# A change to a kernel

A Trainium2 kernel in Tile for eight cores. Each change is traced through the code before it is run; then its result is given, and at the end why.

## The inputs

From the reference program:

~~~python
D_MODEL = 1024
BATCH = 1
SEQ = 256
DEPTH = 2
D_FF = 2816
NORM_EPS = 1e-6
HY_WIDTH = D_MODEL // 4
HY_ORDER = 2
HY_SHORT = 3
HY_BANDS = 16
HY_EMB = 1 + 2 * HY_BANDS
HY_FILTER_HIDDEN = 64
HY_FAST_DECAY_PCT = 0.3
HY_SLOW_DECAY_PCT = 1.5
HY_DECAY_TARGET = 1e-2
HY_DECAY_SHIFT = 0.0
HY_IN = (HY_ORDER + 1) * HY_WIDTH
MLA_HEADS = 4
MLA_QK_NOPE = 128
MLA_QK_ROPE = 64
MLA_V_HEAD = 128
MLA_Q_LORA = D_MODEL // 4
MLA_KV_LORA = D_MODEL // 8
MLA_WIDTH = MLA_HEADS * MLA_V_HEAD
ROPE_BASE = 10000.0
Q_BLOCK = 128
GLA_HEADS = 4
GLA_WIDTH = D_MODEL // 4
GLA_KEY = GLA_WIDTH // 2
GLA_DK = GLA_KEY // GLA_HEADS
GLA_DV = GLA_WIDTH // GLA_HEADS
GLA_GATE_RANK = 16
GLA_GATE_NORM = 16.0
GLA_CHUNK = 64
MIX_WIDTH = HY_WIDTH + MLA_WIDTH + GLA_WIDTH
IN_SPLITS = (HY_IN, MLA_Q_LORA, MLA_KV_LORA, MLA_QK_ROPE, GLA_KEY, GLA_KEY, GLA_WIDTH, GLA_GATE_RANK, GLA_GATE_RANK, GLA_WIDTH)
IN_WIDTH = sum(IN_SPLITS)
kernel_name = 'hybrid_hyena_mla_gla_macaron_encoder'
~~~

The reference program's inputs, by name, type and shape, before any split over the cores:

~~~text
x: bfloat16 [1, 256, 1024]
ffn1_norm: bfloat16 [2, 1024]
ffn1_w_gate: bfloat16 [2, 1024, 2816]
ffn1_w_up: bfloat16 [2, 1024, 2816]
ffn1_w_down: bfloat16 [2, 2816, 1024]
mix_norm: bfloat16 [2, 1024]
w_in: bfloat16 [2, 1024, 2016]
hy_conv_w: bfloat16 [2, 3, 768]
hy_conv_b: bfloat16 [2, 768]
hy_filt_w1: bfloat16 [2, 33, 64]
hy_filt_b1: bfloat16 [2, 64]
hy_filt_freq1: bfloat16 [2, 64]
hy_filt_w2: bfloat16 [2, 64, 64]
hy_filt_b2: bfloat16 [2, 64]
hy_filt_freq2: bfloat16 [2, 64]
hy_filt_w3: bfloat16 [2, 64, 1024]
hy_skip: bfloat16 [2, 2, 256]
hy_out_norm: bfloat16 [2, 256]
mla_q_norm: bfloat16 [2, 256]
mla_w_uq: bfloat16 [2, 256, 768]
mla_kv_norm: bfloat16 [2, 128]
mla_w_ukv: bfloat16 [2, 128, 1024]
mla_out_norm: bfloat16 [2, 512]
gla_w_gate_fwd: bfloat16 [2, 16, 128]
gla_b_gate_fwd: bfloat16 [2, 128]
gla_w_gate_bwd: bfloat16 [2, 16, 128]
gla_b_gate_bwd: bfloat16 [2, 128]
gla_head_norm: bfloat16 [2, 64]
w_out: bfloat16 [2, 1024, 1024]
ffn2_norm: bfloat16 [2, 1024]
ffn2_w_gate: bfloat16 [2, 1024, 2816]
ffn2_w_up: bfloat16 [2, 1024, 2816]
ffn2_w_down: bfloat16 [2, 2816, 1024]
final_norm: bfloat16 [1024]
~~~

## The kernel

This version passes the check below. Parts that the changes do not touch are left out, as marked.

~~~python
import math
import numpy as np
import ml_dtypes
import concourse.bass as bass
from concourse import mybir
BF = mybir.dt.bfloat16
F32 = mybir.dt.float32
H16 = mybir.dt.float16
A = mybir.AluOpType
AF = mybir.ActivationFunctionType
AX = mybir.AxisListType
RG = [list(range(8))]
EPS = 1e-6
ALL8 = ("core_a", "core_b", "hbm")
LNEXP = "natural_log_exp_and_others"
SILU = "silu_and_others"
S = 256
TWO = {"XG", "ST", "xs", "xg", "g1", "s1", "u1", "sq", "st", "Rb", "h0", "h1", "h2"}
CH = ((0, 128), (128, 128), (256, 96))
def input_shard_spec():
    return {
        "ffn1_w_gate": (None, None, ALL8),
        "ffn1_w_up": (None, None, ALL8),
        "ffn1_w_down": (None, None, ALL8),
        "ffn2_w_gate": (None, None, ALL8),
        "ffn2_w_up": (None, None, ALL8),
        "ffn2_w_down": (None, None, ALL8),
        "w_out": (None, None, ALL8),
        "mla_w_uq": (None, None, ("core_a", "core_b")),
        "mla_w_ukv": (None, None, ("core_a", "core_b")),
    }
def _consts():
# ... lines 33 to 38 left out
    F = np.concatenate([fa, fb], 1)
    tile_rows = lambda m: m.reshape(-1, 128, m.shape[1]).transpose(1, 0, 2).reshape(128, -1)
    s = np.arange(256)
    TF = (s[:, None] <= s[None, :]) / 16.0
    TB = (s[:, None] >= s[None, :]) / 16.0
# ... lines 44 to 56 left out
    alt_row[0] = alt
    cb = np.concatenate([np.eye(128), tri], 1)
    cs = np.concatenate([gs, sel.reshape(24, -1), alt_row], 1)
    BIG = 30000.0
# ... lines 61 to 69 left out
    for T in range(2):
# ... lines 71 to 81 left out
        X = slice(128 * (1 - T), 128 * (1 - T) + 128)
        for d in range(2):
# ... lines 84 to 87 left out
            if d == 0:
                nq[d, 1, O1] = 0
                nk[d, 1, K0] = 0
            else:
                nq[d, 1, O0] = 0
                nk[d, 1, K1] = 0
# ... lines 94 to 97 left out
        for d in range(2):
            for g in range(4):
                rc[:, d, g] = (TF if d == 0 else TB)[:, refs[d][g]]
        rc = rc.reshape(2, 128, 2, 4).transpose(1, 0, 2, 3)
        cn.append(np.concatenate([nq.transpose(1, 0, 2).reshape(4, 256), nk.transpose(1, 0, 2).reshape(4, 512)], 1))
# ... lines 103 to 113 left out
    wp = win.reshape(2, 128, 8, 32).transpose(2, 1, 0, 3).reshape(8, 128, 64)
    b16 = ml_dtypes.bfloat16
    f32 = np.float32
    return (
        cb.astype(f32).astype(b16),
        tile_rows(F).astype(np.float16),
        cs.astype(f32).astype(b16),
# ... lines 121 to 126 left out
def kernel(tc, ins, outs):
    nc = tc.nc
    V, AC, PE, PL = nc.vector, nc.scalar, nc.tensor, nc.gpsimd
    pid = nc.partition_id()
    T = pid & 1
    hd = nc.s_assert_within(pid >> 1, 0, 3)
    cb_d, fm_d, cs_d, ct_d, cn_d, cf_d, z_d, w_d = [
        nc.inline_tensor(a, name="cst_" + n) for a, n in zip(_consts(), ("b", "m", "s", "t", "n", "f", "z", "w"))
    ]
    issued = []
    FH = {}
    def ld(**kw):
        issued.append(nc.sync.dma_start(**kw))
        return issued[-1]
# ... lines 141 to 147 left out
    ):
        def ps(dt=F32):
            return pp.tile([128, 512 if dt == F32 else 1024], dt, name="ps", tag="ps")
        def at(shape, dt, name, **kw):
            kw.setdefault("bufs", 2 if name in TWO else 1)
            return ap.tile(shape, dt, name=name, tag=name, **kw)
        xt = wp.tile([128, 2, 1024], BF, name="xt")
        for t in range(2):
            (ld, ld2)[t](out=xt[:, t, :], in_=ins["x"][0, t * 128 : t * 128 + 128, :])
        xo = wp.tile([128, 2, 128], BF, name="xo")
        cb = wp.tile([128, 896], BF, name="cb")
        ld2(out=cb[:, 0:128], in_=cb_d[:, 0:128])
        ident = cb[:, 0:128]
        Fm = wp.tile([128, 2, 512], H16, name="Fm")
        Gb = wp.tile([128, 2, 256], H16, name="Gb")
        cs = wp.tile([24, 896], BF, name="cs")
        GS = cs[0:4, 0:128]
        SEL = cs[:, 128:640].rearrange("p (c m) -> p c m", c=4)
        def cum(d, H, c0, n):
            return cb[:, bass.ds(c0 + (256 + 384 * d - 128 * H), n)]
        g0 = wp.tile([128, 8], BF, name="g0")
        ld2(out=g0[:], in_=ins["ffn1_norm"][0].rearrange("(k p) -> p k", p=128))
        ld(out=xo[:], in_=ins["x"][0, :, bass.ds(pid * 128, 128)].rearrange("(t p) d -> p t d", p=128))
        def load_gu(nm, l):
            wg = wp.tile([128, 8, 352], BF, name=f"{nm}g{l}", tag="wg", bufs=2)
            wu = wp.tile([128, 8, 352], BF, name=f"{nm}u{l}", tag="wu", bufs=2)
            for half in range(2):
                k = slice(4 * half, 4 * half + 4)
                r = slice(512 * half, 512 * half + 512)
                ld(out=wg[:, k, :], in_=ins[nm + "_w_gate"][l, r, :].rearrange("(k p) c -> p k c", p=128))
                ld(out=wu[:, k, :], in_=ins[nm + "_w_up"][l, r, :].rearrange("(k p) c -> p k c", p=128))
            return wg, wu
        def load_d(nm, l):
            wd = wp.tile([128, 3, 8, 128], BF, name=f"{nm}d{l}", tag="wd", bufs=2)
            src = ins[nm + "_w_down"][l].rearrange("(R f) c -> f R c", R=8)
            for c, (c0, n) in enumerate(CH):
                ld(out=wd[0:n, c, :, :], in_=src[c0 : c0 + n])
            return wd
        gu = {}
        dn = {}
        mixw = [dict(), dict()]
        own = bass.ds(pid * 128, 128)
        own32 = bass.ds(pid * 32, 32)
        def cols2(nm, name, sl=None, n=128, p0=0):
            v = wp.tile([128, 2], BF, name=name)
            src = ins[nm][:, sl] if sl is not None else ins[nm][:, :]
            ld(out=v[p0 : p0 + n, :], in_=src.rearrange("l p -> p l"))
            for l in range(2):
                mixw[l][name] = v[:, l : l + 1]
        def load_filt():
            w1 = wp.tile([33, 2, 64], BF, name="fw1")
            nc.gpsimd.dma_start(out=w1[:], in_=ins["hy_filt_w1"][:, :, :].rearrange("l a b -> a l b"))
            w2 = wp.tile([128, 64], BF, name="fw2")
            nc.gpsimd.dma_start(out=w2[:], in_=ins["hy_filt_w2"][:, :, :].rearrange("l a b -> (l a) b"))
            bfv = wp.tile([128, 4], BF, name="fb")
            for j, nm in enumerate(("hy_filt_b1", "hy_filt_freq1", "hy_filt_b2", "hy_filt_freq2")):
                nc.gpsimd.dma_start(out=bfv[:, j : j + 1], in_=ins[nm][:, :].rearrange("l a -> (l a)").unsqueeze(1))
            return w1, w2, bfv
        def load_small_a():
            cols2("mix_norm", "mix_g", own)
            cols2("mla_kv_norm", "kv_g")
            qg = wp.tile([128, 2, 2], BF, name="qg")
            ld(out=qg[:], in_=ins["mla_q_norm"][:, :].rearrange("l (k p) -> p l k", p=128))
            wuq = wp.tile([128, 2, 2, 192], BF, name="wuq")
            ld(out=wuq[:].rearrange("p l k c -> p (l k) c"), in_=ins["mla_w_uq"][:, :, :].rearrange("l (k p) c -> p (l k) c", p=128))
            wukv = wp.tile([128, 2, 256], BF, name="wukv")
            ld(out=wukv[:], in_=ins["mla_w_ukv"][:, :, :].rearrange("l p c -> p l c"))
            wz = wp.tile([33, 2, 64], BF, name="wz")
            PL.memset(wz[:], 0.0)
            hsl = bass.ds(hd * 32, 32)
            ld(out=wz[0:16, :, 0:32], in_=ins["gla_w_gate_fwd"][:, :, hsl].rearrange("l a b -> a l b"))
            ld(out=wz[16:32, :, 32:64], in_=ins["gla_w_gate_bwd"][:, :, hsl].rearrange("l a b -> a l b"))
            ld(out=wz[32:33, :, 0:32], in_=ins["gla_b_gate_fwd"][:, hsl].unsqueeze(0))
            ld(out=wz[32:33, :, 32:64], in_=ins["gla_b_gate_bwd"][:, hsl].unsqueeze(0))
            for l in range(2):
                mixw[l].update(q_g=qg[:, l, :], wuq_raw=wuq[:, l], kv=wukv[:, l, :], wz=wz[:, l, :])
        def load_conv():
            cw = wp.tile([96, 2, 3], BF, name="cw")
            cbi = wp.tile([96, 2], BF, name="cbi")
            for j in range(3):
                sl = bass.ds(pid * 32 + j * 256, 32)
                for l in range(2):
                    nc.gpsimd.dma_start(out=cw[32 * j : 32 * j + 32, l, :], in_=ins["hy_conv_w"][l, :, sl].rearrange("a b -> b a"))
                nc.gpsimd.dma_start(out=cbi[32 * j : 32 * j + 32, :], in_=ins["hy_conv_b"][:, sl].rearrange("l b -> b l"))
            for l in range(2):
                mixw[l].update(cw=cw[:, l, :], cb=cbi[:, l : l + 1])
        def load_small_b():
            hg = wp.tile([64, 2], BF, name="hg")
            for j in range(2):
                ld(out=hg[32 * j : 32 * j + 32, :], in_=ins["hy_out_norm"][:, own32].rearrange("l p -> p l"))
            cols2("mla_out_norm", "mo_g", bass.ds(hd * 128, 128))
            cols2("gla_head_norm", "gh_g", None, 64, 64)
            cols2("ffn2_norm", "f2_g", own)
            nx = wp.tile([128, 2], BF, name="nx")
            ld(out=nx[:, 0:1], in_=ins["ffn1_norm"][1, own].unsqueeze(1))
            ld(out=nx[:, 1:2], in_=ins["final_norm"][own].unsqueeze(1))
            for l in range(2):
                mixw[l].update(hy_g=hg[:, l : l + 1], nx_g=nx[:, l : l + 1])
        def mix_cols(l):
            wi = ins["w_in"][l]
            cols = lambda c0, n: wi[:, c0 : c0 + n].rearrange("(k p) c -> p k c", p=128)
            dcols = lambda e, n: wi[:, bass.ds(e, n)].rearrange("(k p) c -> p k c", p=128)
            return cols, dcols
        def load_mix_a(l):
            cols, dcols = mix_cols(l)
            wH = wp.tile([128, 8, 96], BF, name=f"wH{l}")
            for j in range(3):
                ld(out=wH[:, :, 32 * j : 32 * j + 32], in_=dcols(pid * 32 + 256 * j, 32))
            wA = wp.tile([128, 8, 128], BF, name=f"wA{l}")
            V.memset(wA[:, :, 32:64], 0.0)
            ld(out=wA[:, :, 0:32], in_=cols(1728, 32))
            ld(out=wA[:, :, 64:128], in_=dcols(hd * 64 + 1760, 64))
            mixw[l].update(wA=wA, wH=wH)
        def load_mix_b(l):
            wi = ins["w_in"][l]
            wM = wp.tile([128, 8, 512], BF, name=f"wM{l}")
            for j in range(4):
                ld(out=wM[:, 2 * j : 2 * j + 2, 0:448], in_=wi[256 * j : 256 * j + 256, 768:1216].rearrange("(k p) c -> p k c", p=128))
            mixw[l]["wM"] = wM
        def load_mix_c(l):
            cols, dcols = mix_cols(l)
            wQ = wp.tile([128, 8, 128], BF, name=f"wQ{l}")
            wK = wp.tile([128, 8, 128], BF, name=f"wK{l}")
            ld(out=wQ[:, :, 0:32], in_=dcols(hd * 32 + 1216, 32))
            ld(out=wK[:, :, 0:32], in_=dcols(hd * 32 + 1344, 32))
            wV = wp.tile([128, 8, 64], BF, name=f"wV{l}")
            ld(out=wV[:], in_=dcols(hd * 64 + 1472, 64))
            mixw[l].update(wQ=wQ, wK=wK, wV=wV)
        def load_wo(l):
            w = mixw[l]
            wo = ins["w_out"][l]
            woM = wp.tile([128, 4, 128], BF, name=f"woM{l}")
            ld(out=woM[:], in_=wo[256:768, :].rearrange("(h p) c -> p h c", p=128))
            woX = wp.tile([128, 8, 128], BF, name=f"woX{l}")
            for j in range(2):
                ld(out=woX[32 * j : 32 * j + 32, :, :], in_=wo[0:256, :].rearrange("(R p) c -> p R c", p=32))
            ld(out=woX[64:128, 0:4, :], in_=wo[768:1024, :].rearrange("(h p) c -> p h c", p=64))
            w.update(woM=woM, woX=woX)
        fw1, fw2, fbv = load_filt()
        zt = wp.tile([33, 256], F32, name="zt")
        nc.gpsimd.dma_start(out=zt[:], in_=z_d[:, :])
        load_conv()
        gu[0, 1] = load_gu("ffn1", 0)
        fw3 = wp.tile([128, 4, 32], BF, name="fw3")
        for l in range(2):
            ld(out=fw3[64 * l : 64 * l + 64], in_=ins["hy_filt_w3"][l].rearrange("h (j c) -> h j c", j=4)[:, :, own32])
        sk = wp.tile([1, 2, 2, 32], BF, name="sk")
        ld(out=sk[:], in_=ins["hy_skip"][:, :, own32].unsqueeze(0))
        wnd = wp.tile([128, 2, 32], F32, name="wnd")
        ld(out=wnd[:], in_=w_d[bass.ds(pid, 1)].rearrange("a p (h c) -> p (a h) c", h=2))
        dn[0, 1] = load_d("ffn1", 0)
        ld(out=Fm[:].rearrange("p h f -> p (h f)"), in_=fm_d[:, :])
        ld(out=cs[:], in_=cs_d[:, :])
        load_small_a()
        load_mix_a(0)
        load_mix_b(0)
        load_mix_c(0)
        ld(out=cb[:, 128:896], in_=cb_d[:, 128:896])
        ctt = wp.tile([128, 528], BF, name="ctt")
        ld(out=ctt[:], in_=ct_d[bass.ds(T, 1)].rearrange("a p c -> p (a c)"))
        cnt = wp.tile([4, 768], BF, name="cnt")
        ld(out=cnt[:], in_=cn_d[bass.ds(T, 1)].rearrange("a p c -> p (a c)"))
        MK = ctt[:, 0:512]
        RC = ctt[:, 512:528].rearrange("p (h d g) -> p h d g", h=2, d=2)
        NQ = cnt[:, 0:256].rearrange("p (d t) -> p d t", d=2)
        NK = cnt[:, 256:768].rearrange("p (d t) -> p d t", d=2)
        cft = wp.tile([128, 516], H16, name="cft")
        ld(out=cft[:], in_=cf_d[bass.ds(T, 1)].rearrange("a p c -> p (a c)"))
        COSQ, SINQ, CSK, GST = cft[:, 0:128], cft[:, 128:256], cft[:, 256:512], cft[:, 512:516]
        load_small_b()
        def later(gate, f, *a):
            n0 = len(issued)
            r = f(*a)
            dep = mybir.DependencyInfo(mybir.DependencyClass.Sync, mybir.DependencyReason.DATA)
            tc.add_manual_dep(issued[n0].ins, gate.ins.name, dep, reason="load window")
            return r
        g0f = wp.tile([128, 8], F32, name="g0f")
        V.tensor_copy(g0f[:], g0[:])
        zb = wp.tile([128, 512], BF, name="zb")
        V.memset(zb[:], 0.0)
        pwarm = pw.tile([128, 512], F32, name="pwarm")
        def warm(n):
            for _ in range(n):
                PE.matmul(pwarm[:], lhsT=zb[:, 0:128], rhs=zb[:], start=True, stop=True)
        identh = wp.tile([128, 128], H16, name="identh")
        V.tensor_copy(identh[:], ident)
        ones = wp.tile([128, 4], BF, name="ones")
        V.memset(ones[:, 0:1], 1.0)
        V.memset(ones[:, 1:2], 1.0 / 1024)
        V.memset(ones[:, 2:3], 1.0 / 256)
        onesb = wp.tile([128, 3, 128], BF, name="onesb")
# ... lines 339 to 341 left out
        epst = wp.tile([128, 3], F32, name="epst")
# ... lines 343 to 345 left out
        st3 = wp.tile([128, 2, 3], BF, name="st3")
# ... lines 347 to 350 left out
        def rsqrt(out, src, tmp, scale=1.0, bias=None):
            FH["ln"] = AC.activation(tmp, src, AF.Ln, scale=scale, bias=epst[0 : tmp.shape[0], 0:1] if bias is None else bias)
            AC.activation(out, tmp, AF.Exp, scale=-0.5)
        AC.preload_act_table_set(LNEXP)
        ss4 = at([128, 2, 2], F32, "ss4")
        for half in range(2):
            for j in range(2):
                src, acc = xt[:, half, j * 512 : j * 512 + 512], ss4[:, half, j : j + 1]
                junk = ps()
                if j:
                    AC.activation(junk[:], src, AF.Square, accum_out=acc)
                else:
                    V.scalar_tensor_tensor(junk[:], src, 1.0, src, op0=A.mult, op1=A.mult, accum_out=acc)
        ss0 = at([128, 2], F32, "ss0")
# ... lines 365 to 369 left out
        XG = at([128, 8, S], H16, "XG")
        xtn = ap.tile([128, 2, 1024], H16, name="xtn", tag="YG", bufs=1)
# ... lines 372 to 374 left out
        for half in range(2):
            hs = slice(half * 128, half * 128 + 128)
            for kk in range(0, 8, 4):
# ... lines 378 to 380 left out
                if kk == 0:
                    V.tensor_tensor(
                        XG[:, kk : kk + 4, hs],
                        p[:, 0:512].rearrange("p (k t) -> p k t", k=4),
                        g0[:, kk : kk + 4].unsqueeze(2).to_broadcast([128, 4, 128]),
                        op=A.mult,
                    )
                else:
                    for k in range(kk, kk + 4):
                        AC.activation(XG[:, k, hs], p[:, (k - kk) * 128 : (k - kk) * 128 + 128], AF.Copy, scale=g0f[:, k : k + 1])
        xs = at([128, S], F32, "xs")
        p = ps(BF)
        for half in range(2):
            PE.transpose(p[:, half * 128 : half * 128 + 128], xo[:, half, :], ident)
        V.tensor_copy(xs[:], p[:, 0:256])
        def make_rb(pM, scale):
            tmp = at([128, S], F32, "lnM")
            Rb = at([128, S], F32, "Rb")
            rsqrt(Rb[:], pM[:, 0:S], tmp[:], scale=scale)
            return Rb
        def hilo_stat_mm(ST):
            pM = ps()
            PE.matmul(pM[:, 0:S], lhsT=onesb[0:8, 0, :], rhs=ST[:], start=True, stop=True)
            return pM
        def x_exchange(xg, xs, fill=None):
            XG = at([128, 8, S], BF, "XG")
            ST = at([8, S], BF, "ST")
            sq = at([128, S], BF, "sq")
            AC.activation(sq[:], xs[:], AF.Square)
            pst = ps()
            PE.matmul(pst[0:1, 0:S], lhsT=ones[:, 0:1], rhs=sq[:], start=True, stop=True)
            st = at([1, S], BF, "st")
            V.tensor_copy(st[:], pst[0:1, 0:S])
            with tc.collective(replica_groups=RG, shared_outs=[XG[:], ST[:]], sems=2) as cc:
                s0, s1 = cc.sems
                cc.remote_dma_broadcast_einops(XG[:], xg[:], remote_sem=s0, repeat="R p f -> S p R f")
                cc.remote_dma_broadcast_einops(ST[:], st[:], remote_sem=s1, repeat="R p f -> S (R p) f")
                cc.wait_inc(s0, 16, acquire=[XG[:]])
                cc.wait_inc(s1, 16, acquire=[ST[:]])
            if fill is not None:
                fill()
            warm(5)
            return XG, ST
        def ffn(XG, pM, mscale, wgu, wd, xs, gain, fills={}, win=None):
            wg, wu = wgu
            if pM is not None:
                Rb = make_rb(pM, mscale)
                AC.preload_act_table_set(SILU)
                if win is not None:
                    later(FH["ln"], win, 1)
            if "p" in fills:
                fills["p"]()
            HG = at([128, 3, 8, S], BF, "HG", bufs=1)
            hs = []
            for c, (c0, n) in enumerate(CH):
                pg, pu = ps(), ps()
                for k in range(8):
                    PE.matmul(pg[0:n, 0:S], lhsT=wg[:, k, c0 : c0 + n], rhs=XG[:, k, :], start=(k == 0), stop=(k == 7))
                for k in range(8):
                    PE.matmul(pu[0:n, 0:S], lhsT=wu[:, k, c0 : c0 + n], rhs=XG[:, k, :], start=(k == 0), stop=(k == 7))
                s1 = at([128, S], F32, "s1")
                h = at([128, S], BF, f"h{c}")
                if pM is None:
                    AC.activation(s1[0:n, :], pg[0:n, 0:S], AF.Silu)
                    V.tensor_tensor(h[0:n, :], pu[0:n, 0:S], s1[0:n, :], op=A.mult)
                else:
                    g1 = at([128, S], F32, "g1")
                    V.tensor_tensor(g1[0:n, :], pg[0:n, 0:S], Rb[0:n, :], op=A.mult)
                    AC.activation(s1[0:n, :], g1[0:n, :], AF.Silu)
                    u1 = at([128, S], F32, "u1")
                    V.tensor_tensor(u1[0:n, :], s1[0:n, :], Rb[0:n, :], op=A.mult)
                    V.tensor_tensor(h[0:n, :], pu[0:n, 0:S], u1[0:n, :], op=A.mult)
                hs.append(h)
                if c in fills:
                    fills[c]()
            AC.preload_act_table_set(LNEXP)
            pd = ps()
            with tc.collective(replica_groups=RG, shared_outs=[HG[:, 0], HG[:, 1], HG[0:96, 2]], sems=3) as cc:
                for c, (c0, n) in enumerate(CH):
                    cc.remote_dma_broadcast_einops(HG[0:n, c], hs[c][0:n, :], remote_sem=cc.sems[c], repeat="R p f -> S p R f")
                for c, (c0, n) in enumerate(CH):
                    cc.wait_inc(cc.sems[c], 16, acquire=[HG[0:n, c]])
            xgp = at([128, S], F32, "xgp")
            V.tensor_scalar(xgp[:], xs[:], gain[:, 0:1], None, op0=A.mult)
            hg = at([128, 1], F32, "hgain")
            V.tensor_scalar(hg[:], gain[:, 0:1], 0.5, None, op0=A.mult)
            for c, (c0, n) in enumerate(CH):
                if c == 2 and "d1" in fills:
                    fills["d1"]()
                if c:
                    warm(2 if c == 1 else 1)
                for r in range(8):
                    PE.matmul(
                        pd[:, 0:S], lhsT=wd[0:n, c, r, :], rhs=HG[0:n, c, r, :], start=(c == 0 and r == 0), stop=(c == 2 and r == 7)
                    )
            xg = at([128, S], BF, "xg")
            V.scalar_tensor_tensor(xg[:], pd[:, 0:S], hg[:, 0:1], xgp[:], op0=A.mult, op1=A.add)
            xn = at([128, S], F32, "xs")
            V.scalar_tensor_tensor(xn[:], pd[:, 0:S], 0.5, xs[:], op0=A.mult, op1=A.add)
            return xn, xg
        TWO_PI = 2.0 * math.pi
        MAGIC = 12582912.0
        def sin_layer(pz, b, fr, name):
            a = at([128, S], F32, "fa")
            V.tensor_scalar(a[:], pz, b, fr, op0=A.add, op1=A.mult)
            n1 = at([128, S], F32, "fn")
            V.tensor_scalar(n1[:], a[:], 1.0 / TWO_PI, MAGIC, op0=A.mult, op1=A.add)
            n2 = at([128, S], F32, "fn2")
            V.tensor_scalar(n2[:], n1[:], MAGIC, None, op0=A.subtract)
            r = at([128, S], F32, "fn")
            V.scalar_tensor_tensor(r[:], n2[:], -TWO_PI, a[:], op0=A.mult, op1=A.add)
            r2 = at([128, S], F32, "fa")
            V.tensor_scalar(r2[:], r[:], 3.1415925, -3.1415925, op0=A.min, op1=A.max)
            return r2
        def sin_act(r2, name):
            o = at([128, S], F32, name)
            AC.activation(o[:], r2[:], AF.Sin)
            return o
        def filters_prep():
            w1 = at([33, 128], F32, "f1")
            V.tensor_copy(w1[:], fw1[:].rearrange("p a b -> p (a b)"))
            w2 = at([128, 128], F32, "f2")
            V.memset(w2[:], 0.0)
            for l in range(2):
                V.tensor_copy(w2[64 * l : 64 * l + 64, 64 * l : 64 * l + 64], fw2[64 * l : 64 * l + 64, :])
            w3 = at([128, 128], F32, "f3")
            V.tensor_copy(w3[:], fw3[:].rearrange("p a b -> p (a b)"))
            FH.update(w1=w1, w2=w2, w3=w3)
        def filters_hidden1():
            p1 = ps()
            PE.matmul(p1[:, 0:S], lhsT=FH["w1"][:], rhs=zt[:], start=True, stop=True)
            FH["a1"] = sin_layer(p1[:, 0:S], fbv[:, 0:1], fbv[:, 1:2], "fh1")
        def filters_hidden2():
            FH["h1"] = sin_act(FH["a1"], "fh1")
            p2 = ps()
            PE.matmul(p2[:, 0:S], lhsT=FH["w2"][:], rhs=FH["h1"][:], start=True, stop=True)
            FH["h2"] = sin_act(sin_layer(p2[:, 0:S], fbv[:, 2:3], fbv[:, 3:4], "fh2"), "fh2")
        def filters_taps():
            h2, w3 = FH["h2"], FH["w3"]
            h = at([128, 2, 2, 4, 32], F32, "hflt")
            for l in range(2):
# ... lines 522 to 525 left out
                for H in range(2):
                    V.tensor_tensor(
                        h[:, H, l],
                        p3[:, H * 128 : H * 128 + 128].rearrange("p (a c) -> p a c", a=4),
                        wnd[:, H, :].unsqueeze(1).to_broadcast([128, 4, 32]),
                        op=A.mult,
                    )
# ... lines 533 to 537 left out
            for H in range(2):
                V.tensor_tensor(hsum[:, H], hv[:, H, :, 0, :], hv[:, H, :, 1, :], op=A.add)
                V.tensor_tensor(hdif[:, H], hv[:, H, :, 0, :], hv[:, H, :, 1, :], op=A.subtract)
            FH.update(hsum=hsum, hdif=hdif)
        def filters_spectra():
            hsum, hdif = FH["hsum"], FH["hdif"]
            V.tensor_copy(Gb[:], Fm[:, :, 256:512])
            V.memset(Gb[:, :, 0:1], 0.0)
            V.tensor_copy(Gb[0:1, 0, :], cs[0:1, 640:896])
            pk = ps()
            for i in range(4):
                src = hsum if i < 2 else hdif
                for H in range(2):
                    PE.matmul(
                        pk[:, i * 128 : i * 128 + 128],
                        lhsT=Fm[:, H, i * 128 : i * 128 + 128],
                        rhs=src[:, H].rearrange("p a b -> p (a b)"),
                        start=(H == 0),
                        stop=(H == 1),
                    )
            pn = ps()
            for H in range(2):
                PE.matmul(
                    pn[0:1, 0:128],
                    lhsT=Fm[:, H, 256:257],
                    rhs=hsum[:, H].rearrange("p a b -> p (a b)"),
                    start=(H == 0),
                    stop=(H == 1),
                )
            K4 = wp.tile([128, 4, 2, 2, 2, 32], F32, name="K4")
            pkv = pk[:].rearrange("p (i a c) -> p a i c", i=4, a=4)
            sc = 2.0 / 512
            AC.activation(K4[:, :, 1, 1], pkv[:, :, 0:2], AF.Copy, scale=sc)
            AC.activation(K4[:, :, 1, 0], pkv[:, :, 2:4], AF.Copy, scale=sc)
            AC.activation(K4[:, :, 0, 0], pkv[:, :, 0:2], AF.Copy, scale=sc)
            AC.activation(K4[:, :, 0, 1], pkv[:, :, 2:4], AF.Copy, scale=-sc)
            V.memset(K4[0:1, :, 1, 0, 0, :], 0.0)
            V.memset(K4[0:1, :, 0, 1, 0, :], 0.0)
            AC.activation(K4[0:1, :, 0, 0, 0, :], pkv[0:1, :, 0, :], AF.Copy, scale=0.5 * sc)
            V.tensor_scalar(
                K4[0:1, :, 1, 1, 0, :], pn[0:1, 0:128].rearrange("p (a c) -> p a c", a=4), 0.5 * sc, None, op0=A.mult
            )
            FH["K4"] = K4
        def prep_mix(l):
            w = mixw[l]
            for g in range(1, 4):
                V.tensor_copy(w["wQ"][:, :, 32 * g : 32 * g + 32], w["wQ"][:, :, 0:32])
                V.tensor_copy(w["wK"][:, :, 32 * g : 32 * g + 32], w["wK"][:, :, 0:32])
            cwf = wp.tile([96, 2], F32, name=f"cwf{l}")
            V.tensor_copy(cwf[:, 0:1], w["cw"][:, 1:2])
            V.tensor_copy(cwf[:, 1:2], w["cb"][:, 0:1])
            w["cwf"] = cwf
            V.tensor_copy(w["wM"][:, :, 448:480], w["wM"][:, :, 416:448])
            V.tensor_copy(w["wM"][:, :, 480:512], w["wM"][:, :, 384:416])
            qa = wp.tile([128, 2, 2, 128], BF, name=f"qa{l}")
            raw = w["wuq_raw"]
            for j in range(2):
                V.tensor_copy(qa[:, :, 0, 64 * j : 64 * j + 64], raw[:, :, 128:192])
                V.tensor_copy(qa[:, :, 1, 64 * j : 64 * j + 32], raw[:, :, 160:192])
                V.tensor_copy(qa[:, :, 1, 64 * j + 32 : 64 * j + 64], raw[:, :, 128:160])
            w["qa"] = qa
        def mixers(l, XG, ST, xs, gain):
            w = mixw[l]
            ownq = bass.ds(T * 128, 128)
            K4 = FH["K4"]
            wM = w["wM"]
            def proj(lhs, n, rhs=None, N=S):
                p = ps()
                for k in range(8):
                    PE.matmul(p[0:n, 0:N], lhsT=lhs(k), rhs=XG[:, k, :] if rhs is None else rhs(k), start=(k == 0), stop=(k == 7))
                return p
            def abs_exp_ln(src, n, p0, nm):
                a = at([128, n], F32, nm + "a")
                AC.activation(a[p0:128, :], src, AF.Abs)
                e = at([128, n], F32, nm + "e")
                AC.activation(e[p0:128, :], a[p0:128, :], AF.Exp, scale=-1.0)
                ll = at([128, n], F32, nm + "l")
                AC.activation(ll[p0:128, :], e[p0:128, :], AF.Ln, bias=1.0)
                return ll
            def dft(rhs):
                pU = ps()
                for i in range(4):
                    for H in range(2):
                        PE.matmul(
                            pU[:, i * 32 : i * 32 + 32], lhsT=Fm[:, H, i * 128 : i * 128 + 128], rhs=rhs(H), start=(H == 0), stop=(H == 1)
                        )
                return pU
            def spectrum(pU, o):
                pr = at([128, 2, 128], F32, "pr")
                V.tensor_tensor(
                    pr[:],
                    pU[:, 0:128].unsqueeze(1).to_broadcast([128, 2, 128]),
                    K4[:, 2 * l + o].rearrange("p r a f c -> p r (a f c)"),
                    op=A.mult,
                )
                Y = at([128, 2, 64], BF, "Yf")
                V.tensor_tensor(Y[:], pr[:, :, 0:64], pr[:, :, 64:128], op=A.add)
                return Y[:].rearrange("p r (f c) -> p (r f) c", f=2)
            def idft(Yv):
                py = ps()
                for H in range(2):
                    for i in range(4):
                        PE.matmul(
                            py[:, H * 32 : H * 32 + 32], lhsT=Fm[:, i, H * 128 : H * 128 + 128] if i < 2 else Gb[:, i - 2, H * 128 : H * 128 + 128], rhs=Yv[:, i, :], start=(i == 0), stop=(i == 3)
                        )
                return py[:, 0:64].rearrange("p (h c) -> p h c", h=2)
            pH = proj(lambda k: w["wH"][:, k, :], 96)
            pM = hilo_stat_mm(ST)
            for H in range(2):
                PE.matmul(pM[:, 256 + H : 257 + H], lhsT=ST[:, H * 128 : H * 128 + 128], rhs=ones[0:8, 1:2], start=True, stop=True)
            Rb = make_rb(pM, 1.0)
            pA = proj(lambda k: w["wA"][:, k, :], 128)
            Mc = at([128, 2], F32, "Mc")
            V.tensor_scalar(Mc[:], pM[:, 256:258], EPS, None, op0=A.add)
            lnc = at([128, 2], F32, "lnc")
            AC.activation(lnc[:], Mc[:], AF.Ln)
            rc = at([128, 2], F32, "rc")
            rbi = AC.activation(rc[:], lnc[:], AF.Exp, scale=-0.5)
            if l == 0:
                later(rbi, load_wo, 0)
                gu[0, 2] = load_gu("ffn2", 0)
                dn[0, 2] = load_d("ffn2", 0)
                gu[1, 1] = load_gu("ffn1", 1)
                dn[1, 1] = load_d("ffn1", 1)
                load_mix_c(1)
            else:
                later(rbi, load_wo, 1)
                gu[1, 2] = load_gu("ffn2", 1)
                dn[1, 2] = load_d("ffn2", 1)
            up = at([96, S + 2], F32, "up")
            PL.memset(up[:, 0:1], 0.0)
            PL.memset(up[:, S + 1 : S + 2], 0.0)
            gg = at([33, S], BF, "gg")
            PL.memset(gg[32:33, :], 1.0)
            V.tensor_tensor(up[:, 1 : S + 1], pH[0:96, 0:S], Rb[0:96, :], op=A.mult)
            V.tensor_tensor(gg[0:32, :], pA[0:32, 0:S], Rb[0:32, :], op=A.mult)
            c0 = at([96, S], F32, "c0")
            AC.activation(c0[:], up[:, 1 : S + 1], AF.Identity, scale=w["cwf"][:, 0:1], bias=w["cwf"][:, 1:2])
            c1 = at([96, S], F32, "c1")
            V.scalar_tensor_tensor(c1[:], up[:, 0:S], w["cw"][:, 0:1], c0[:], op0=A.mult, op1=A.add)
            c2 = at([96, S], BF, "c2")
            V.scalar_tensor_tensor(c2[:], up[:, 2 : S + 2], w["cw"][:, 2:3], c1[:], op0=A.mult, op1=A.add)
            rr = at([128, 128], F32, "rr")
            V.tensor_tensor(rr[64:128, :], pA[64:128, ownq], Rb[64:128, ownq], op=A.mult)
            pkv = proj(lambda k: wM[:, k, 256:384], 128)
            EM = at([128, S], F32, "EM")
            AC.activation(EM[:], pM[:, 0:S], AF.Identity, scale=EPS, bias=epst[:, 2:3])
            sqk = at([128, S], BF, "sqk")
            AC.activation(sqk[:], pkv[:, 0:S], AF.Square)
            pz = ps()
            for H in range(2):
                PE.matmul(pz[:, H * 64 : H * 64 + 64], lhsT=gg[:, H * 128 : H * 128 + 128], rhs=w["wz"][:], start=True, stop=True)
            zl = abs_exp_ln(pz[:, 0:128], 128, 0, "z")
            pcq = ps()
            for m in range(2):
                for k in range(8):
                    PE.matmul(
                        pcq[:, m * 128 : m * 128 + 128], lhsT=wM[:, k, m * 128 : m * 128 + 128], rhs=XG[:, k, ownq], start=(k == 0), stop=(k == 7)
                    )
            px = ps()
            CSR = at([128, S], F32, "CSR")
            PL.tensor_tensor(CSR[:], CSK, Rb[:], op=A.mult)
            pu = ps(BF)
            u = at([128, 2, 96], BF, "u")
            for H in range(2):
                PE.transpose(pu[:, H * 96 : H * 96 + 96], c2[:, H * 128 : H * 128 + 128], ident[0:96, 0:96])
            AC.copy(u[:].rearrange("p a b -> p (a b)"), pu[:, 0:192])
            pss = ps()
            PE.matmul(pss[:, 0:S], lhsT=onesb[:, 1, :], rhs=sqk[:], start=True, stop=True)
            tk = at([128, S], F32, "tk")
            V.tensor_tensor(tk[:], pss[:, 0:S], EM[:], op=A.add)
            for k in range(8):
                PE.matmul(px[:, 256:384], lhsT=w["wQ"][:, k, :], rhs=XG[:, k, ownq], start=(k == 0), stop=(k == 7))
            pU = dft(lambda H: u[:, H, 0:32])
            gl = at([128, 128], BF, "gl")
            V.scalar_tensor_tensor(gl[:], pz[:, 0:128], 0.0, zl[:], op0=A.min, op1=A.subtract)
            g4 = at([128, 2, 2, 4, 32], BF, "g4")
            for H in range(2):
                V.tensor_copy(
                    g4[:, H],
                    gl[:, H * 64 : H * 64 + 64].rearrange("p (d c) -> p d c", d=2).unsqueeze(2).to_broadcast([128, 2, 4, 32]),
                )
            Fk = at([128, S], F32, "Fk")
            lk = at([128, S], F32, "lk")
            AC.activation(lk[:], tk[:], AF.Ln)
            AC.activation(Fk[:], lk[:], AF.Exp, scale=-0.5)
            cqs = at([128, 2, 128], H16, "cqs")
            for m in range(2):
                V.tensor_scalar(cqs[:, m, :], pcq[:, m * 128 : m * 128 + 128], w["q_g"][:, m : m + 1], None, op0=A.mult)
            Yv = spectrum(pU, 0)
            pref = ps()
            for d in range(2):
                for H in range(2):
# ... lines 731 to 733 left out
            rt = at([128, 2, 4], F32, "rt")
            V.tensor_tensor(rt[:], pref[:, 0:8].rearrange("p (d g) -> p d g", d=2), GST.unsqueeze(1).to_broadcast([128, 2, 4]), op=A.mult)
            ref = at([128, 2, 2], F32, "ref")
            V.reduce_sum(ref[:, 0, :], rt[:], axis=AX.X)
# ... lines 738 to 756 left out
            for jj in range(3):
                for m in range(2):
                    PE.matmul(
                        pq[:, jj * 128 : jj * 128 + 128],
                        lhsT=w["wuq_raw"][:, m, 0:128] if jj == 0 else w["qa"][:, m, jj - 1, :],
                        rhs=cqs[:, m, :],
                        start=(m == 0),
# ... lines 764 to 767 left out
            q4 = at([128, 128], F32, "q4")
            V.scalar_tensor_tensor(q4[:], px[:, 256:384], 32.0**-0.5, Rb[:, ownq], op0=A.mult, op1=A.mult)
            pk = ps()
            PE.matmul(pk[:, 0:S], lhsT=w["kv"][:, 0:128], rhs=ckn[:], start=True, stop=True)
# ... lines 772 to 778 left out
            AC.copy(kn[:], pk[:, 0:S])
            pU = dft(lambda H: zh[:, H, :])
            eq = at([128, 2, 128], F32, "eq")
            ek = at([128, 2, S], F32, "ek")
# ... lines 783 to 786 left out
            for k in range(8):
                PE.matmul(px[:, 0:S], lhsT=wM[:, k, 384:512], rhs=XG[:, k, :], start=(k == 0), stop=(k == 7))
            vm = at([128, S], H16, "vm")
            V.tensor_copy(vm[:], pk[:, 256:512])
            qr1 = at([128, 128], F32, "qr1")
            V.tensor_tensor(qr1[:], pq[:, 128:256], COSQ, op=A.mult)
            qr2 = at([128, 128], F32, "qr2")
            V.tensor_tensor(qr2[:], pq[:, 256:384], SINQ, op=A.mult)
            qr = at([128, 128], H16, "qr")
            V.tensor_tensor(qr[:], qr1[:], qr2[:], op=A.add)
            tq = at([128, 1], F32, "tq")
            V.scalar_tensor_tensor(tq[:], Mc[:, bass.ds(T, 1)], EPS, pq[:, 384:385], op0=A.mult, op1=A.add)
            lq = at([128, 1], F32, "lq")
            AC.activation(lq[:], tq[:], AF.Ln)
            fq = at([128, 1], F32, "fq")
            AC.activation(fq[:], lq[:], AF.Exp, scale=-0.5, bias=epst[:, 1:2])
            krt = at([128, S], H16, "krt")
            V.tensor_tensor(krt[:], px[:, 0:S], CSR[:], op=A.mult)
            rl = abs_exp_ln(rr[64:128, :], 128, 64, "r")
            sg_l = at([128, 128], F32, "sgl")
            V.scalar_tensor_tensor(sg_l[64:128, :], rr[64:128, :], 0.0, rl[64:128, :], op0=A.min, op1=A.subtract)
            cv2 = idft(Yv)
            pK = proj(lambda k: w["wK"][:, k, :], 128)
            psc = ps()
            PE.matmul(psc[:, 0:S], lhsT=qn[:], rhs=kn[:], start=True, stop=False)
            PE.matmul(psc[:, 0:S], lhsT=qr[:], rhs=krt[:], start=False, stop=True)
            yh = at([128, 2, 32], BF, "yh")
            V.tensor_tensor(yh[:], cv2, u[:, :, 64:96], op=A.mult)
            for H in range(2):
                for k in range(8):
                    PE.matmul(
                        px[:, 384 + H * 64 : 448 + H * 64],
                        lhsT=XG[:, k, H * 128 : H * 128 + 128],
                        rhs=w["wV"][:, k, :],
                        start=(k == 0),
                        stop=(k == 7),
                    )
            k4 = at([128, S], F32, "k4")
            V.tensor_tensor(k4[:], pK[:, 0:S], Rb[:], op=A.mult)
            mx = at([128, 1], F32, "mx")
            V.reduce_max(mx[:], psc[:, 0:S], axis=AX.X)
            nb = at([128, 1], F32, "nb")
            V.scalar_tensor_tensor(nb[:], mx[:], -1.0, fq[:], op0=A.mult, op1=A.mult)
# ... lines 830 to 832 left out
            qE = at([128, 2, 128], BF, "qE")
            V.tensor_tensor(qE[:], eq[:], q4[:].unsqueeze(1).to_broadcast([128, 2, 128]), op=A.mult)
            sg = at([128, 128], F32, "sg")
            AC.activation(sg[64:128, :], sg_l[64:128, :], AF.Exp)
            rg = at([128, 128], F32, "rg")
            V.scalar_tensor_tensor(rg[64:128, :], rr[64:128, :], w["gh_g"][64:128, 0:1], sg[64:128, :], op0=A.mult, op1=A.mult)
            kE = at([128, 2, S], BF, "kE")
            V.tensor_tensor(kE[:], ek[:], k4[:].unsqueeze(1).to_broadcast([128, 2, S]), op=A.mult)
            pty = ps(BF)
            PE.transpose(pty[0:64, 0:128], yh[:].rearrange("p h c -> p (h c)"), ident)
# ... lines 843 to 852 left out
            for H in range(2):
                AC.activation(vg[:, H, :], px[:, 384 + H * 64 : 448 + H * 64], AF.Copy, scale=rc[:, H : H + 1])
            V.tensor_scalar(yt[0:64, 128:256], pty[0:64, 0:128], w["hy_g"][:, 0:1], None, op0=A.mult)
            ri = at([128, 1], F32, "rinv")
# ... lines 857 to 877 left out
            PE.matmul(psg[64:128, 0:128], lhsT=onesb[64:128, 2, 0:64], rhs=sqg[64:128, :], start=True, stop=True)
            pst = ps()
            PE.matmul(pst[0:3, 0:128], lhsT=st3[0:64, 0, :], rhs=sqh[:], start=True, stop=False)
            PE.matmul(pst[0:3, 0:128], lhsT=st3[:, 1, :], rhs=sqo[:], start=False, stop=True)
            V.tensor_scalar(yt[:, 0:128], po[:, 0:128], w["mo_g"][:, 0:1], None, op0=A.mult)
            lg = at([128, 128], F32, "lg")
# ... lines 884 to 886 left out
            sty = at([3, 128], BF, "sty")
            V.tensor_copy(sty[:], pst[0:3, 0:128])
            y1 = at([128, 128], F32, "y1")
            V.tensor_tensor(y1[64:128, :], pog[64:128, 0:128], rsg[64:128, :], op=A.mult)
            V.tensor_tensor(yt[64:128, 128:256], y1[64:128, :], rg[64:128, :], op=A.mult)
            YG = at([128, 8, S], BF, "YG", bufs=1)
            YS = at([24, 128], BF, "YS", bufs=1)
# ... lines 894 to 904 left out
            RS = at([128, 512], F32, "RS")
# ... lines 906 to 924 left out
            x1 = at([128, S], F32, "x1")
            V.tensor_tensor(x1[:], pg_[:, 0:S], xs[:], op=A.add)
            t1 = at([128, S], F32, "t1")
            for H in range(2):
                hs_ = slice(H * 128, H * 128 + 128)
                V.tensor_tensor(t1[:, hs_], ph2[H][:, 0:128], RS[:, hs_], op=A.mult)
            V.tensor_tensor(t1[:], t1[:], x1[:], op=A.add)
            t2 = at([128, S], F32, "t2")
            V.tensor_tensor(t2[:], pm_[:, 0:S], RS[:, S : 2 * S], op=A.mult)
            xn = at([128, S], F32, "xs")
            V.tensor_tensor(xn[:], t1[:], t2[:], op=A.add)
            xg = at([128, S], BF, "xg")
            V.tensor_scalar(xg[:], xn[:], gain[:, 0:1], None, op0=A.mult)
            return xn, xg
        for l in range(2):
            w = mixw[l]
            if l == 0:
                fills = {"p": filters_prep, 1: filters_hidden1, 2: filters_hidden2, "d1": filters_taps}
                xs, xg = ffn(XG, None, 1.0, gu[0, 1], dn[0, 1], xs, w["mix_g"], fills)
            else:
                XG, ST = x_exchange(xg, xs)
                xs, xg = ffn(XG, hilo_stat_mm(ST), 1.0, gu[1, 1], dn[1, 1], xs, w["mix_g"], win=load_mix_a)
            XG, ST = x_exchange(xg, xs, (lambda: (filters_spectra(), prep_mix(0))) if l == 0 else (lambda: prep_mix(1)))
            xs, xg = mixers(l, XG, ST, xs, w["f2_g"])
            XG, ST = x_exchange(xg, xs)
            xs, xg = ffn(XG, hilo_stat_mm(ST), 1.0, gu[l, 2], dn[l, 2], xs, w["nx_g"], win=load_mix_b if l == 0 else None)
        pf = ps(BF)
        for H in range(2):
            PE.transpose(pf[:, H * 128 : H * 128 + 128], xg[:, H * 128 : H * 128 + 128], ident)
        fx = at([128, 2, 128], BF, "fx")
        V.tensor_copy(fx[:].rearrange("p a b -> p (a b)"), pf[:, 0:S])
        sq = at([128, S], BF, "sq")
        AC.activation(sq[:], xs[:], AF.Square)
        pst = ps()
        PE.matmul(pst[0:1, 0:S], lhsT=ones[:, 0:1], rhs=sq[:], start=True, stop=True)
        st = at([1, S], BF, "st")
        V.tensor_copy(st[:], pst[0:1, 0:S])
        FX = wp.tile([128, 2, 8, 128], BF, name="FX")
        ST = at([8, S], BF, "ST")
        with tc.collective(replica_groups=RG, shared_outs=[FX[:], ST[:]], sems=2) as cc:
            s0, s1 = cc.sems
            cc.remote_dma_broadcast_einops(FX[:], fx[:], remote_sem=s0, repeat="R p t f -> S p t R f")
            cc.remote_dma_broadcast_einops(ST[:], st[:], remote_sem=s1, repeat="R p f -> S (R p) f")
            cc.wait_inc(s0, 16, acquire=[FX[:]])
            cc.wait_inc(s1, 16, acquire=[ST[:]])
        pc = ps()
        for H in range(2):
            PE.matmul(pc[:, H : H + 1], lhsT=ST[:, H * 128 : H * 128 + 128], rhs=ones[0:8, 1:2], start=True, stop=True)
        lnc = at([128, 2], F32, "lnc")
        AC.activation(lnc[:], pc[:, 0:2], AF.Ln, bias=epst[:, 0:1])
        rc = at([128, 2], F32, "rc")
        AC.activation(rc[:], lnc[:], AF.Exp, scale=-0.5)
        of = wp.tile([128, 2, 1024], BF, name="of")
# ... lines 978 to 981 left out
~~~

## The check

Each version is built for the chip and then run in the instruction-level simulator with its race detector on. The run must end, and the outputs must be finite and agree with the reference within bounds. A version can fail by a data race, a semaphore race, a deadlock, NaN or inf, wrong values, a read of memory that it has not written, or a refusal by the build. The simulator fills memory that was never written with NaN and refuses most reads of bytes that still belong to an earlier tile. Tile gives a tile its slot at its first write; tiles of one tag take their slots in the order in which the code first writes them, while other ready work may be reordered; a deadlock over slots is found when the kernel is built. The race detector takes semaphore waits and drains, with what follows from them, as order. Queue order serves between TensorE's matmuls and transposes, except in the row-tile case below; on another engine it does not order a compute instruction's write after an earlier compute instruction's read, whatever the distance. It also counts as data races, when nothing orders them, two engines on one PSUM bank and 32-partition quadrant, reads included; two matmuls from different row tiles of one tiling mode into one bank and quadrant; and two Pool instructions in which different Q7 cores both read or both write the same 16 partitions, the cores being counted from each operand's start partition. A wait on an engine's compute instruction covers its earlier compute instructions. Most reads of SBUF or PSUM bytes last written under another tensor's name are refused, padding included.

## Change 1, to the kernel above

~~~diff
--- before.py
+++ after.py
@@ -266,10 +266,10 @@
             mixw[l]["wM"] = wM
         def load_mix_c(l):
             cols, dcols = mix_cols(l)
-            wQ = wp.tile([128, 8, 128], BF, name=f"wQ{l}")
-            wK = wp.tile([128, 8, 128], BF, name=f"wK{l}")
-            ld(out=wQ[:, :, 0:32], in_=dcols(hd * 32 + 1216, 32))
-            ld(out=wK[:, :, 0:32], in_=dcols(hd * 32 + 1344, 32))
+            wQ = wp.tile([128, 8, 32], BF, name=f"wQ{l}")
+            wK = wp.tile([128, 8, 32], BF, name=f"wK{l}")
+            ld(out=wQ[:], in_=dcols(hd * 32 + 1216, 32))
+            ld(out=wK[:], in_=dcols(hd * 32 + 1344, 32))
             wV = wp.tile([128, 8, 64], BF, name=f"wV{l}")
             ld(out=wV[:], in_=dcols(hd * 64 + 1472, 64))
             mixw[l].update(wQ=wQ, wK=wK, wV=wV)
@@ -301,20 +301,22 @@
         load_small_a()
         load_mix_a(0)
         load_mix_b(0)
-        load_mix_c(0)
-        ld(out=cb[:, 128:896], in_=cb_d[:, 128:896])
         ctt = wp.tile([128, 528], BF, name="ctt")
-        ld(out=ctt[:], in_=ct_d[bass.ds(T, 1)].rearrange("a p c -> p (a c)"))
         cnt = wp.tile([4, 768], BF, name="cnt")
-        ld(out=cnt[:], in_=cn_d[bass.ds(T, 1)].rearrange("a p c -> p (a c)"))
         MK = ctt[:, 0:512]
         RC = ctt[:, 512:528].rearrange("p (h d g) -> p h d g", h=2, d=2)
         NQ = cnt[:, 0:256].rearrange("p (d t) -> p d t", d=2)
         NK = cnt[:, 256:768].rearrange("p (d t) -> p d t", d=2)
         cft = wp.tile([128, 516], H16, name="cft")
-        ld(out=cft[:], in_=cf_d[bass.ds(T, 1)].rearrange("a p c -> p (a c)"))
         COSQ, SINQ, CSK, GST = cft[:, 0:128], cft[:, 128:256], cft[:, 256:512], cft[:, 512:516]
-        load_small_b()
+        def load_late():
+            ld(out=cft[:], in_=cf_d[bass.ds(T, 1)].rearrange("a p c -> p (a c)"))
+            ld(out=cb[:, 128:896], in_=cb_d[:, 128:896])
+            ld(out=ctt[:], in_=ct_d[bass.ds(T, 1)].rearrange("a p c -> p (a c)"))
+            ld(out=cnt[:], in_=cn_d[bass.ds(T, 1)].rearrange("a p c -> p (a c)"))
+            load_mix_c(0)
+            load_small_b()
+            load_wo(0)
         def later(gate, f, *a):
             n0 = len(issued)
             r = f(*a)
@@ -410,7 +412,7 @@
             pst = ps()
             PE.matmul(pst[0:1, 0:S], lhsT=ones[:, 0:1], rhs=sq[:], start=True, stop=True)
             st = at([1, S], BF, "st")
-            V.tensor_copy(st[:], pst[0:1, 0:S])
+            FH["st"] = V.tensor_copy(st[:], pst[0:1, 0:S])
             with tc.collective(replica_groups=RG, shared_outs=[XG[:], ST[:]], sems=2) as cc:
                 s0, s1 = cc.sems
                 cc.remote_dma_broadcast_einops(XG[:], xg[:], remote_sem=s0, repeat="R p f -> S p R f")
@@ -580,9 +582,6 @@
             FH["K4"] = K4
         def prep_mix(l):
             w = mixw[l]
-            for g in range(1, 4):
-                V.tensor_copy(w["wQ"][:, :, 32 * g : 32 * g + 32], w["wQ"][:, :, 0:32])
-                V.tensor_copy(w["wK"][:, :, 32 * g : 32 * g + 32], w["wK"][:, :, 0:32])
             cwf = wp.tile([96, 2], F32, name=f"cwf{l}")
             V.tensor_copy(cwf[:, 0:1], w["cw"][:, 1:2])
             V.tensor_copy(cwf[:, 1:2], w["cb"][:, 0:1])
@@ -654,8 +653,7 @@
             rc = at([128, 2], F32, "rc")
             rbi = AC.activation(rc[:], lnc[:], AF.Exp, scale=-0.5)
             if l == 0:
-                later(rbi, load_wo, 0)
-                gu[0, 2] = load_gu("ffn2", 0)
+                gu[0, 2] = later(rbi, load_gu, "ffn2", 0)
                 dn[0, 2] = load_d("ffn2", 0)
                 gu[1, 1] = load_gu("ffn1", 1)
                 dn[1, 1] = load_d("ffn1", 1)
@@ -707,7 +705,7 @@
             tk = at([128, S], F32, "tk")
             V.tensor_tensor(tk[:], pss[:, 0:S], EM[:], op=A.add)
             for k in range(8):
-                PE.matmul(px[:, 256:384], lhsT=w["wQ"][:, k, :], rhs=XG[:, k, ownq], start=(k == 0), stop=(k == 7))
+                PE.matmul(px[:, 256:384], lhsT=w["wQ"][:, k, :].unsqueeze(1).to_broadcast([128, 4, 32]), rhs=XG[:, k, ownq], start=(k == 0), stop=(k == 7))
             pU = dft(lambda H: u[:, H, 0:32])
             gl = at([128, 128], BF, "gl")
             V.scalar_tensor_tensor(gl[:], pz[:, 0:128], 0.0, zl[:], op0=A.min, op1=A.subtract)
@@ -806,7 +804,7 @@
             sg_l = at([128, 128], F32, "sgl")
             V.scalar_tensor_tensor(sg_l[64:128, :], rr[64:128, :], 0.0, rl[64:128, :], op0=A.min, op1=A.subtract)
             cv2 = idft(Yv)
-            pK = proj(lambda k: w["wK"][:, k, :], 128)
+            pK = proj(lambda k: w["wK"][:, k, :].unsqueeze(1).to_broadcast([128, 4, 32]), 128)
             psc = ps()
             PE.matmul(psc[:, 0:S], lhsT=qn[:], rhs=kn[:], start=True, stop=False)
             PE.matmul(psc[:, 0:S], lhsT=qr[:], rhs=krt[:], start=False, stop=True)
@@ -944,7 +942,7 @@
             else:
                 XG, ST = x_exchange(xg, xs)
                 xs, xg = ffn(XG, hilo_stat_mm(ST), 1.0, gu[1, 1], dn[1, 1], xs, w["mix_g"], win=load_mix_a)
-            XG, ST = x_exchange(xg, xs, (lambda: (filters_spectra(), prep_mix(0))) if l == 0 else (lambda: prep_mix(1)))
+            XG, ST = x_exchange(xg, xs, (lambda: (later(FH["st"], load_late), filters_spectra(), prep_mix(0))) if l == 0 else (lambda: prep_mix(1)))
             xs, xg = mixers(l, XG, ST, xs, w["f2_g"])
             XG, ST = x_exchange(xg, xs)
             xs, xg = ffn(XG, hilo_stat_mm(ST), 1.0, gu[l, 2], dn[l, 2], xs, w["nx_g"], win=load_mix_b if l == 0 else None)
~~~

### Trace

1. The hunks in diff order.
 - `load_mix_c`: `wQ{l}` and `wK{l}` shrink from [128, 8, 128] to [128, 8, 32], and each DMA fills the whole tile.
 - Preamble: the loads of `cb[:, 128:896]`, `ctt`, `cnt` and `cft`, with `load_mix_c(0)` and `load_small_b()`, move into `load_late`. `load_wo(0)` joins them. The tile objects `cb`, `ctt`, `cnt` and `cft` and their views stay where they were.
 - `x_exchange`: the `tensor_copy` into `st` is kept as `FH["st"]`.
 - `prep_mix`: twelve VectorE copies that replicated wQ and wK go.
 - `mixers`, l = 0: the `rbi` gate now heads `load_gu("ffn2", 0)`.
 - The px[:, 256:384] and pK matmuls take `lhsT` as a [128, 4, 32] broadcast.
 - Main loop: the l = 0 fill begins with `later(FH["st"], load_late)`.

2. Are the shrunken tiles filled completely? `dcols(hd * 32 + 1216, 32)` has shape [128, 8, 32], which matches `wQ[:]`. For hd = 3 the columns are 1312 to 1343, and wK reads 1440 to 1471. The splits start at 768 + 256 + 128 + 64 = 1216 for q and 1344 for k, each 128 wide, so both stay inside their sections. Each tile falls from 2048 to 512 bytes per partition. Every byte has a DMA writer under the tile's own name.

3. Does the broadcast give the old stationary operand? `w["wQ"][:, k, :]` is [128, 32]; `unsqueeze(1)` gives [128, 1, 32], and broadcasting gives free steps (0, 1) and counts (4, 32). Column 32g + c reads element c. For column 0 that is c = 0; for column 70, g = 2 and c = 6; for column 127, g = 3 and c = 31. The removed copies put `wQ[:, :, 0:32]` at 32g for g = 1, 2, 3, hence the same values. K is 128, M is 4 · 32 = 128, N is 128 for q and 256 for pK. The outputs are 512 and 1024 bytes, each within one bank.

4. Is a zero-step stationary operand legal? The operand sits in SBUF, its partitions come from dim 0, and the later dims are element steps along the partition; the Trainium skill's SBUF page describes an operand as a start address with step and count pairs, in a 4-D layout. Two free dims fit that. Fast weight load, which the TensorE page ties to 128 columns of non-fp32, reads four chunks of 32 columns, packed or strided, with the allowed column step spanning −1,023 to 1,024, a range that includes 0 and 1. The chunk formula quoted there speaks of one column step, while this pattern has two; the skill does not say how a two-dim stationary pattern is split. No printed rule refuses it. A refusal by the builder remains the residual doubt.

5. Which waits left with the twelve copies? Formerly PE waited on VectorE, and VectorE on the wQ and wK DMAs. Now PE depends on those DMAs directly. The tile history sees a DMA write of `wQ[:]` and a matmul read of `wQ[:, k, :]`, so a wait is generated, as it must be for `wM[:, k, 256:384]`, columns which only DMAs write. In layer 1, `load_mix_c(1)` is traced in `mixers` of layer 0, before the layer-1 matmuls. No other printed reader uses columns 32 to 127.

6. Does any reader precede `load_late` in trace order? The fill of the l = 0 `x_exchange` runs after the first `ffn` and before `mixers(0)`.
 - `cft`: CSK, COSQ, SINQ and GST are read in `mixers`.
 - `cb[:, 128:896]`: reached through `cum`, whose printed definition has no printed caller outside the omitted parts of `mixers`. `ident` uses only columns 0 to 127, still loaded by `ld2` at the start.
 - `ctt` and `cnt`: MK, RC, NQ and NK have no printed reader before `mixers`.
 - `filters_spectra` reads `cs` and `Fm`, whose loads were not moved.
 - The omitted lines around `onesb`, `st3` and inside `filters_taps` cannot be inspected and are not counted either way.

7. Do the dictionary keys exist in time? The first `ffn` uses `w["mix_g"]`, from `load_small_a`, which stayed. `prep_mix(0)` reads cw and cb (`load_conv`), wM (`load_mix_b(0)`) and `wuq_raw` (`load_small_a`); it no longer touches wQ. `w["f2_g"]` is evaluated when `mixers` is called, after the fill. `hy_g`, `mo_g` and `gh_g` are used inside it, and `nx_g` later still. `load_small_b` sets both layers. `load_late` calls functions defined above it, and `later` is defined before the fill runs. The dictionary access closes.

8. Is the gate set and the right one? `FH["st"] = V.tensor_copy(...)` precedes `fill()` in the same call. `later` records n0 = len(issued), runs `load_late`, and gates `issued[n0]`, the cft DMA. `gate.ins.name` was previously taken from activation results; the VectorE builder returning an instruction with `.ins` is the ordinary form. Later exchanges overwrite `FH["st"]`, but nothing uses it again.

9. Can the gate close a cycle? The cft DMA waits for st, which needs pst, sq, xs, then `ffn` of layer 0: gu[0,1], dn[0,1], the HG broadcast and the filter fills. All those loads are traced earlier on the sync queue and none waits for cft. The exchange itself needs xg and st, not cft. After the gate come loads into single tiles with no earlier holder. They cannot wait for a `mixers` instruction. No cycle follows.

10. Does moving `load_wo(0)` disturb the window in `mixers`? woM0 and woX0 have their own names, written once. `gu[0, 2] = later(rbi, load_gu, "ffn2", 0)` returns (wg, wu), as before. Tag `wg` has two slots: gu[0,1] holds one, gu[0,2] takes the second, gu[1,1] waits for the ffn1 matmuls of layer 0, finished before `rbi`. The first-write order of wg, wu and wd is unchanged. Two `wd` slots go the same way.

11. Does the late write of `cb[:, 128:896]` race with readers of `ident`? Columns 0 to 127 and 128 to 895 are disjoint bytes in one tile, and any dependency kept by the tile history only adds order. The DMAs overlap remote broadcasts, but none is a transposing DMA and none shares a destination with HG, XG or ST. That access pair is disjoint.

12. Weighing: the values are identical, all printed readers follow their loads, the gate points backward, and space shrinks. The riskiest new access is the broadcast `lhsT`; its closing line is `.unsqueeze(1).to_broadcast([128, 4, 32])` over a tile filled by `ld(out=wQ[:], ...)`, giving 128 valid columns. The remaining possibilities are a builder refusal of that pattern, then an early reader in omitted lines. The forecast is a pass.

Verdict before the run: it passes the check (chance of passing: 84 in 100).

### Result

The version was refused by the build.

~~~text
AssertionError: matmul: the stationary operand (lhsT) lowers to [[256, 128], [0, 4], [1, 32]], which must be a [K, M] pattern with exactly one free dimension (got 3 dims including the partition dim); slice or rearrange lhsT so its free dims merge (the compiler back end: "RHS AP can only have one free dimension")
~~~

## Trying a fix

The build refuses a stationary operand with two free dims. In [[256, 128], [0, 4], [1, 32]], 256 is the narrowed row of 8 · 32 elements over 128 partitions; [0, 4] and [1, 32] come from `.unsqueeze(1).to_broadcast([128, 4, 32])`. Steps 0 and 1 cannot merge. The wQ matmul, traced first, and the wK projection lower identically; change 1 introduced both. The repair chosen here is to supply 128 columns with one step, each group holding the same 32 values. Merely dropping the broadcast would give M = 32. Four DMAs per tile into a 128-column tile replicate the values at load, keeping the late loads and the removal of the twelve VectorE copies; restoring those copies would also do, but would undo more of the change. Both matmuls then take `w["wQ"][:, k, :]` and `w["wK"][:, k, :]` plainly.

~~~diff
--- before.py
+++ after.py
@@ -267,8 +267,9 @@
         def load_mix_c(l):
             cols, dcols = mix_cols(l)
-            wQ = wp.tile([128, 8, 32], BF, name=f"wQ{l}")
-            wK = wp.tile([128, 8, 32], BF, name=f"wK{l}")
-            ld(out=wQ[:], in_=dcols(hd * 32 + 1216, 32))
-            ld(out=wK[:], in_=dcols(hd * 32 + 1344, 32))
+            wQ = wp.tile([128, 8, 128], BF, name=f"wQ{l}")
+            wK = wp.tile([128, 8, 128], BF, name=f"wK{l}")
+            for g in range(4):
+                ld(out=wQ[:, :, 32 * g : 32 * g + 32], in_=dcols(hd * 32 + 1216, 32))
+                ld(out=wK[:, :, 32 * g : 32 * g + 32], in_=dcols(hd * 32 + 1344, 32))
             wV = wp.tile([128, 8, 64], BF, name=f"wV{l}")
             ld(out=wV[:], in_=dcols(hd * 64 + 1472, 64))
@@ -706,5 +707,5 @@
             V.tensor_tensor(tk[:], pss[:, 0:S], EM[:], op=A.add)
             for k in range(8):
-                PE.matmul(px[:, 256:384], lhsT=w["wQ"][:, k, :].unsqueeze(1).to_broadcast([128, 4, 32]), rhs=XG[:, k, ownq], start=(k == 0), stop=(k == 7))
+                PE.matmul(px[:, 256:384], lhsT=w["wQ"][:, k, :], rhs=XG[:, k, ownq], start=(k == 0), stop=(k == 7))
             pU = dft(lambda H: u[:, H, 0:32])
             gl = at([128, 128], BF, "gl")
@@ -805,5 +806,5 @@
             V.scalar_tensor_tensor(sg_l[64:128, :], rr[64:128, :], 0.0, rl[64:128, :], op0=A.min, op1=A.subtract)
             cv2 = idft(Yv)
-            pK = proj(lambda k: w["wK"][:, k, :].unsqueeze(1).to_broadcast([128, 4, 32]), 128)
+            pK = proj(lambda k: w["wK"][:, k, :], 128)
             psc = ps()
             PE.matmul(psc[:, 0:S], lhsT=qn[:], rhs=kn[:], start=True, stop=False)
~~~

Both operands lower to one free dim of 128 columns at step 1, and the four disjoint writes cover every column with the former values. Space returns to 2048 bytes per partition for each tile, which fitted before. Six more DMAs per layer join the sync queue, in the style of the wH loads. The refusal may have hidden a fault of `load_late` or its gate, most likely a reader in left-out lines; the printed ones are in order. Chance of passing: 88 in 100.

The patched version passed the check.

The pass confirms that 128 real columns per tile satisfy the build and leave the late loads sound in the simulator; the patched version was not run on a chip. The patch cures the fault and adds no wait beyond the loads themselves. It gives up the narrow tiles and takes six more DMAs per layer, while the twelve VectorE copies stay removed. Both printed broadcasts are mended, and no other place needs it.

## Why change 1 failed

The deciding rule comes from the message: a matmul's `lhsT` must lower to the partition dim and exactly one free dim. The dim of four could merge with the run of 32 below it only if its step were 32, and here its step is 0.

Before the change, the copies in `prep_mix` laid the 32 values out four times in a tile of 128 columns, so `w["wQ"][:, k, :]` and `w["wK"][:, k, :]` were single runs.

On a chip. The build refuses this version, so no program exists and nothing reaches a chip.

The trace in hindsight. Step 4 went wrong. It asked the right question, then reasoned that the pattern passes because operands have "a start address with step and count pairs, in a 4-D layout. Two free dims fit that." That layout describes operands in general and does not license a stationary operand with two free dims. The step also noted that the fast-weight-load text speaks of one column step while this pattern has two, yet left this as residual doubt.

The printed code gave a warning: every printed `lhsT` in the passing kernel, such as `wM[:, k, 256:384]` or `wd[0:n, c, r, :]`, has one free run, and the removed copies produced such a run for wQ and wK. The code could raise the suspicion, not prove it.

Step 3's arithmetic on values is right, but equal values do not make the operand legal. Step 12 named the riskiest line correctly and closed it with a line that shows only that the bytes are valid. The patched version passed with the gate and the place of the late loads left as they were, which bears out steps 6 to 9 on those.

To carry over. When a change feeds a matmul's `lhsT` through a broadcast or other view, write out its step and count pairs and check that the free dims merge into one; correct values in every column do not settle that.
